# A change to a kernel

A Trainium2 kernel in raw Bass. Each change is traced through the code before it is run; then its result is given, and at the end why.

## The inputs

From the reference program:

~~~python
D_MODEL = 2048
BATCH = 1
SEQ = 256
DEPTH = 1
CHUNK = 64
Q_BLOCK = 128
FOX_HEADS = 8
FOX_HEAD_DIM = 128
FOX_WIDTH = FOX_HEADS * FOX_HEAD_DIM
HG_HEADS = 8
HG_KEY_DIM = 128
HG_VAL_DIM = 128
HG_KW = HG_HEADS * HG_KEY_DIM
HG_VW = HG_HEADS * HG_VAL_DIM
PEER_HEADS = 8
PEER_NKEYS = 128
PEER_EXPERTS = PEER_NKEYS * PEER_NKEYS
PEER_DKEY = 256
PEER_HALF = PEER_DKEY // 2
PEER_TOPK = 16
PEER_TOK_BLOCK = 128
EPS = 1e-6
SPLIT_SIZES = (FOX_WIDTH, FOX_WIDTH, FOX_WIDTH, FOX_HEADS,
               HG_KW, HG_KW, HG_VW, HG_VW,
               D_MODEL, D_MODEL)
N_IN = sum(SPLIT_SIZES)
kernel_name = "fox_hgrn2_peer_gated_hybrid"
_drawn_inputs = setup_inputs
def setup_inputs(seed: int = 0) -> dict:
    key = jax.random.key(seed)
    ks = jax.random.split(key, 16)
    f32 = jnp.float32
    nrm = lambda k, shape, s: (jax.random.normal(k, shape, f32) * s)
    return {
        "x": nrm(ks[0], (BATCH, SEQ, D_MODEL), 1.0),
        "norm1_g": 1.0 + nrm(ks[1], (DEPTH, D_MODEL), 0.02),
        "w_in": nrm(ks[2], (DEPTH, D_MODEL, N_IN), D_MODEL ** -0.5),
        "fox_f_bias": 2.0 + nrm(ks[3], (DEPTH, FOX_HEADS), 0.1),
        "hg_lb_logits": nrm(ks[4], (DEPTH + 1, HG_KW), 0.1),
        "hg_norm_g": 1.0 + nrm(ks[5], (DEPTH, HG_VW), 0.02),
        "w_a_up": nrm(ks[6], (DEPTH, FOX_WIDTH, D_MODEL), FOX_WIDTH ** -0.5),
        "w_b_up": nrm(ks[7], (DEPTH, HG_VW, D_MODEL), HG_VW ** -0.5),
        "w_o": nrm(ks[8], (DEPTH, D_MODEL, D_MODEL), D_MODEL ** -0.5),
        "norm2_g": 1.0 + nrm(ks[9], (DEPTH, D_MODEL), 0.02),
        "peer_wq": nrm(ks[10], (DEPTH, D_MODEL, PEER_HEADS * PEER_DKEY), D_MODEL ** -0.5),
        "peer_keys": nrm(ks[11], (DEPTH, PEER_HEADS, 2, PEER_NKEYS, PEER_HALF), PEER_HALF ** -0.5),
        "peer_u": nrm(ks[12], (DEPTH, PEER_EXPERTS, D_MODEL), D_MODEL ** -0.5),
        "peer_v": nrm(ks[13], (DEPTH, PEER_EXPERTS, D_MODEL), (PEER_HEADS * PEER_TOPK) ** -0.5),
        "norm_f_g": 1.0 + nrm(ks[14], (D_MODEL,), 0.02),
    }
def setup_inputs(seed=0):
    import zlib
    import numpy as np
    out = dict(_drawn_inputs(seed))
    spreads = {}
    factors = {'norm1_g': 4.518,
     'fox_f_bias': 3.882,
     'hg_lb_logits': 8.0,
     'hg_norm_g': 21.357,
     'norm2_g': 64.0,
     'norm_f_g': 7.763}
    for name, (base, spread) in spreads.items():
        noise = np.random.default_rng([zlib.crc32(name.encode()), seed]).standard_normal(out[name].shape)
        drawn = base * np.exp(spread * noise) if base else spread * noise
        out[name] = __import__('jax').numpy.asarray(drawn.astype(out[name].dtype))
    for name, factor in factors.items():
        out[name] = (out[name] * factor).astype(out[name].dtype)
    return out
~~~

## The kernel

This version passes the check below. Parts that the changes do not touch are left out, as marked.

~~~python
import numpy as np
import concourse.bass as bass
from concourse import mybir
from contextlib import ExitStack
P = 128
S = 256
NT = S // P
D = 2048
KD = D // P
H = 8
HW = H * P
GW = 512
# ... lines 13 to 15 left out
TOPK = 16
NSEL = H * TOPK
# ... lines 18 to 25 left out
def units_of(g):
    narrow = G_AUP <= g < G_GB or (G_GB <= g < G_WO and (g - G_GB) % 2)
    return (HW if narrow else D) // P // UK
UNIT0 = [sum(units_of(i) for i in range(g)) for g in range(G_END + 1)]
LEVELS = 8
MASKED = LEVELS - 1
SLOTS = 8
# ... lines 33 to 40 stand in the diff
VHALF = (slice(0, 768), slice(768, DW))
# ... lines 42 to 55 stand in the diff
    uses = [("vectors", 0)] + [(f"h{n}", n % 2) for n in range(4)]
    for lv in range(MASKED):
# ... lines 58 to 60 left out
    for pair in range(4):
# ... lines 62 to 70 left out
def use_number(name):
    half, count = half_of(name), 0
    for other, h in USES:
        count += h == half
# ... lines 75 to 98 stand in the diff
class Chain:
    def __init__(self, engine, sem):
        self.engine, self.sem, self.n, self.turn = engine, sem, 0, 0
    def link(self, instruction):
        self.n += 1
        instruction.then_inc(self.sem, 1)
        self.engine.wait_ge(self.sem, self.n + self.turn)
# ... lines 106 to 110 left out
def build(nc, x, norm1_g, w_in, fox_f_bias, hg_lb_logits, hg_norm_g, w_a_up, w_b_up, w_o, norm2_g,
          peer_wq, peer_keys, peer_u, v_gather, v_dense, norm_f_g, out):
    fp32, u32, f32r = mybir.dt.float32, mybir.dt.uint32, mybir.dt.float32r
    ALU, ACT, AX = mybir.AluOpType, mybir.ActivationFunctionType, mybir.AxisListType
# ... lines 115 to 125 left out
    with ctx:
        def sb(name, shape, dt=fp32):
            return ctx.enter_context(nc.sbuf_tensor(name, shape, dt))
        def sem(name):
            return ctx.enter_context(nc.semaphore(name))
        ident = sb("ident", [P, P])
# ... lines 132 to 134 left out
        wff = sb("wff", [P, KD, H])
# ... lines 136 to 142 left out
        gsum = sb("gsum", [P, 2, H])
# ... lines 144 to 146 left out
        def at(name, kib, shape, dt=fp32):
            return nc.alloc_sbuf_tensor_at(name, [P, *shape], dt, offset=arena_at + int(kib * 1024))
        X = at("X", 0, [NT, D])
# ... lines 150 to 154 left out
        slots = [at(f"slots{j}", kib, [D]) for j, kib in enumerate(ROW_AT)]
# ... lines 156 to 158 left out
        N1 = at("N1", 112, [NT, D])
# ... lines 160 to 162 left out
        h2T_lo = at("h2T_lo", 128, [KD, S], f32r)
        ya_hi = at("ya_hi", 128, [H, S], f32r)
        ya_lo = at("ya_lo", 136, [H, S], f32r)
        V1 = at("V1", 144, [NT * HW])
        T1 = at("T1", 152, [16 * S])
# ... lines 168 to 181 stand in the diff
            lo, room[0] = room[0], room[0] + int(np.prod(shape)) * 4
            assert room[0] <= 16 * 1024
            return nc.alloc_sbuf_tensor_at(name, [P, *shape], dt, offset=arena_at + 96 * 1024 + lo)
        hid_sum = fox_mask[:, :].rearrange("p (t k) -> p t k", t=NT)
# ... lines 186 to 192 stand in the diff
            assert spot[0] <= 12 * 1024
# ... lines 194 to 200 stand in the diff
        o_hg = Z1[:, 0:8 * S].rearrange("p (t f) -> p t f", t=NT)
        hg_v, hg_gate = N1[:, :, 0:HW], N1[:, :, HW:D]
        fqT = Z2[:, 0:8 * S].rearrange("p (h s) -> p h s", h=H)
        fkT = Z2[:, 8 * S:16 * S].rearrange("p (h s) -> p h s", h=H)
        pqT = T2[:, D:2 * D].rearrange("p (a u s) -> p a u s", a=2, s=S)
# ... lines 206 to 223 left out
        iota_p = ff_room[:, S:S + P]
        acc = ctx.enter_context(nc.psum_tensor("acc", [P, 2, 2 * GW], fp32))
        scr = ctx.enter_context(nc.psum_tensor("scr", [P, 2, 2 * GW], fp32))
        vbank = scr[:, 1, 0:GW]
        iota_ps, iota16_ps = vbank[:, 0:P], vbank[:, P:P + TOPK]
# ... lines 229 to 234 stand in the diff
        hi_ready, lo_ready = sem("hi_ready"), sem("lo_ready")
# ... lines 236 to 259 left out
        h_used = sem("h_used")
        shifted, gate_exp, expert_ready = sem("shifted"), sem("gate_exp"), sem("expert_ready")
        granted, granted_w = sem("granted"), sem("granted_w")
# ... lines 263 to 268 stand in the diff
            sem("a_one"), sem("a_dist"), [sem("a_ready0"), sem("a_ready1_pool"), sem("a_ready1_dve"), sem("a_ready1_act")], sem("b_hot_ready"), sem("hot_used"), sem("scattered"))
        start_landed = [sem(f"start_landed{j}") for j in range(CRING)]
# ... lines 271 to 277 left out
        def _(sp):
            sp.dma_start(vec[:, :], hg_lb_logits.rearrange("l (h p) -> (l h) p", p=P)).then_inc(vec_in, 16)
            for t in (1, 0):
                sp.dma_start(X[:, t, :], x_d[:, t, :]).then_inc(x_in[t], 16)
            sp.dma_start(gain1, norm1_g.partition_broadcast(P).rearrange("q l f -> q (l f)")).then_inc(gain1_in, 16)
            def load(src, cols, m, u, wait=True):
# ... lines 284 to 294 left out
            sp.dma_start(wff[:, :, :], w_in_d[:, :, COL_FF:COL_FF + H]).then_inc(small_in, 16)
            sp.dma_start(ff_bias[:, :], fox_f_bias.rearrange("l h -> h l")).then_inc(small_in, 16)
# ... lines 297 to 302 left out
            with sp.Fori(0, 4) as i:
                for m in range(units_of(G_GB)):
                    load(w_in_d, ds(COL_GB + i * GW, GW), m, UNIT0[G_GB] + m + 6 * i)
                for m in range(units_of(G_GB + 1)):
                    load(w_b_d, ds(i * GW, GW), m, UNIT0[G_GB + 1] + m + 6 * i)
            load_loop(G_WO, 4, w_o_d, 0)
# ... lines 309 to 317 stand in the diff
            for n in range(RAWS, BLOCKS):
                sp.wait_ge(v_ready, 2 * (n - RAWS) + 2)
                sp.sem_inc(granted_w, 1)
                load_v(n)
            for n in range(2 * NT):
                t, cols = n // 2, slice(n % 2 * D // 2, (n % 2 + 1) * D // 2)
                sp.wait_ge(y_ready, n + 1)
                sp.dma_start(out_d[:, t, cols], X[:, t, cols]).then_inc(out_done, 16)
            sp.wait_ge(out_done, 16 * 2 * NT)
        @block.gpsimd
        def _(pool):
# ... lines 329 to 358 left out
            for lv in range(LEVELS):
# ... lines 360 to 362 left out
                e_lo, e_up = halves(level[lv % 2], size)
# ... lines 364 to 376 left out
            pool.wait_ge(merged_split, 4)
# ... lines 378 to 385 stand in the diff
                    pool.wait_ge(group_done, G_END)
                if uses_before(q, j):
# ... lines 388 to 421 stand in the diff
                pool.sem_inc(granted, 1)
                pool.indirect_dma_start(starts[s % CRING][:, :], None, v_gather[:, :],
                                        bass.IndirectOffsetOnAxis(ap=expert[:, s // NSEL, s % NSEL:s % NSEL + 1], axis=0)
                                        ).then_inc(start_landed[s % CRING], 16)
        @block.scalar
        def _(act):
            a = nc.scalar
            def hi(g, m, i=0, per=0):
# ... lines 430 to 433 left out
                a.activation(w_hi[:, m % 2, :, :], raw[:, m % 2, :, :], ACT.Copy).then_inc(hi_ready, 1)
# ... lines 435 to 584 left out
            for t in range(NT):
                a.activation(N1[:, t, :], N1[:, t, :], ACT.Copy, scale=stat[:, 3, t:t + 1]).then_inc(h2_ready, 1)
            hi(G_WQ + 1, 2)
            hi(G_WQ + 1, 3)
# ... lines 589 to 634 stand in the diff
                last.then_inc(a_dist, 1)
# ... lines 636 to 681 stand in the diff
                act.wait_ge(v_landed[n % RAWS], 16 * (n // RAWS + 1))
                if n >= 2:
                    act.wait_ge(v_used, 2 * (n - 2) + 2)
# ... lines 685 to 691 stand in the diff
                act.wait_ge(squared, 1 + 4 * NT + n + 1)
# ... lines 693 to 695 left out
        def _(dve):
# ... lines 697 to 699 left out
            for free in (*acc_free, gb_used):
                dve.sem_inc(free, 1)
            for free in (hot_used, scattered):
                dve.sem_inc(free, 2)
# ... lines 704 to 757 left out
            def copy_group(g, to):
                dve.wait_ge(group_done, g + 1)
                src = acc[:, g % 2, :]
                if len(to.shape) == 3:
                    src = src.rearrange("p (t n) -> p t n", t=NT)
# ... lines 763 to 828 left out
            def place(lv):
# ... lines 830 to 837 left out
                for side in range(2):
                    half = scratch(f"{stem}{'ab'[side]}")
                    to = attn[:, side * H:(side + 1) * H, :]
# ... lines 841 to 1084 left out
            def select_part(t, pair, part):
                us, hs = slice(4 * pair, 4 * pair + 4), slice(2 * pair, 2 * pair + 2)
                ks = slice(2 * pair * TOPK, 2 * (pair + 1) * TOPK)
# ... lines 1088 to 1126 left out
                if part == 7:
# ... lines 1128 to 1130 left out
                    v.tensor_copy(expert[:, t, ks], flat).then_inc(expert_ready, 1)
# ... lines 1132 to 1134 left out
            def copy_q(n):
                copy_group(G_WQ + n, T2[:, D + n % 2 * 2 * GW:D + (n % 2 + 1) * 2 * GW])
                copied(G_WQ + n)
                dve.sem_inc(q_copied, 1)
            def copy_scores(n):
                half = scratch(f"score{n}")
                for t in range(NT):
                    link(v.tensor_scalar(scores[t][:, 4 * n:4 * n + 4, :],
                                         scr[:, half, t * GW:(t + 1) * GW].rearrange("p (u n) -> p u n", n=P),
                                         stat[:, 3, t:t + 1], None, ALU.mult))
# ... lines 1145 to 1154 stand in the diff
                                       ).then_inc(row_used[j], 1)
            lo(G_WQ + 1, 0)
# ... lines 1157 to 1186 left out
            copy_q(3)
            later_part(0)
# ... lines 1189 to 1201 stand in the diff
                    token = slice(n * SC + c, n * SC + c + 1)
# ... lines 1203 to 1241 stand in the diff
                        dot(q)
                    if q % FOUR == 1:
                        for n in parts(i):
# ... lines 1245 to 1273 stand in the diff
                dve.wait_ge(start_landed[s % CRING], 16 * (s // CRING + 1))
                if s:
                    dve.wait_ge(x_added, s)
                v.scalar_tensor_tensor(out=X[:, t, 0:CW], in0=starts[s % CRING][:, :], scalar=weight[:, t, k:k + 1],
                                       in1=X[:, t, 0:CW], op0=ALU.mult, op1=ALU.add).then_inc(x_added, 1)
            low_e(0)
            for n in range(BLOCKS):
                dve.wait_ge(v_hi_ready, n + 1)
                for c, cols in enumerate(VHALF):
                    if n:
                        dve.wait_ge(v_used, 2 * (n - 1) + c + 1)
                    v.tensor_tensor(v_lo[:, cols], v_raw[n % RAWS][:, cols], v_hi[:, n % 2, cols].bitcast(fp32),
                                    ALU.subtract).then_inc(v_ready, 1)
# ... lines 1287 to 1302 left out
        def _(pe):
            t_ = nc.tensor
# ... lines 1305 to 1310 left out
            def transposed_unit(g, m, src, i=0, per=0):
# ... lines 1312 to 1316 left out
                for k in range(UK):
                    kk = m * UK + k
                    for f in range(FB):
                        to, cols = acc[:, g % 2, f * S:(f + 1) * S], slice(f * P, (f + 1) * P)
# ... lines 1321 to 1327 left out
            def natural_unit(g, m, src, i=0, per=0):
# ... lines 1329 to 1333 left out
                for k in range(UK):
                    kk = m * UK + k
                    for t in range(NT):
                        to, cols = acc[:, g % 2, t * GW:(t + 1) * GW], slice(t * P, (t + 1) * P)
# ... lines 1338 to 1354 left out
            def transpose_norm(name, n):
                half = enter(name)
                for k in range(4):
                    for t in range(NT):
                        at0 = k * S + t * P
# ... lines 1360 to 1398 left out
            to = scr[0:H, half, 0:S]
# ... lines 1400 to 1418 left out
            def hg_output(t):
                half = enter(f"o{t}")
                for h in range(H):
                    to, cols = scr[:, half, h * P:(h + 1) * P], slice(h * P, (h + 1) * P)
# ... lines 1423 to 1431 left out
            def logits(pair):
                half = enter(f"qk{pair}")
                for b in range(2):
                    h = 2 * pair + b
                    for t in range(NT):
                        at0, width = b * GW + (0, P)[t], (t + 1) * P
                        to = scr[:, half, at0:at0 + width]
# ... lines 1439 to 1540 left out
            def turn_ij(t):
                if t:
                    pe.wait_ge(gateT_ready, t)
                pe.wait_ge(expert_ready, 4 * t + 4)
# ... lines 1545 to 1581 stand in the diff
                e_cols = slice(n % 2 * P, (n % 2 + 1) * P)
                for c in range(2):
                    pe.wait_ge(v_ready, 2 * n + c + 1)
                    for t in range(NT):
                        flat = (acc, scr)[t][:, :, :].rearrange("p a n -> p (a n)")
                        eh, el = e_hi[:, n // 2 % 2, t, e_cols], e_lo[:, n // 2 % 2, t, e_cols]
                        for at0, end in VPIECES[c]:
                            to, cols = flat[:, at0:end], slice(at0, end)
# ... lines 1590 to 1614 left out
~~~

## The check

Each version is built for the chip and then run in the instruction-level simulator with its race detector on. The run must end, and the outputs must be finite and agree with the reference within bounds. A version can fail by a data race, a semaphore race, a deadlock, NaN or inf, wrong values, a read of memory that it has not written, or a refusal by the build. The simulator fills memory that was never written with NaN and refuses most reads of bytes that still belong to an earlier tile. The race detector takes semaphore waits and drains, with what follows from them, as order. Queue order serves between TensorE's matmuls and transposes, except in the row-tile case below; on another engine it does not order a compute instruction's write after an earlier compute instruction's read, whatever the distance. It also counts as data races, when nothing orders them, two engines on one PSUM bank and 32-partition quadrant, reads included; two matmuls from different row tiles of one tiling mode into one bank and quadrant; and two Pool instructions in which different Q7 cores both read or both write the same 16 partitions, the cores being counted from each operand's start partition. A wait on an engine's compute instruction covers its earlier compute instructions. Most reads of SBUF or PSUM bytes last written under another tensor's name are refused, padding included.

## Change 1, to the kernel above

~~~diff
--- before.py
+++ after.py
@@ -33,8 +33,12 @@
 GATHERS = NT * NSEL
 FOUR = 4
 GROUPS = GATHERS // FOUR
-ROW_AT = (24, 152, 32, 40, 48, 56, 64, 72, 80, 88)
+ROW_AT = (24, 152, 32, 40, 48, 56, 64, 72, 80, 88, 112, 160, 188)
 LAST_TEN = 124
+LAST_EIGHT = 204
+LATE_ROWS = (6, 7, 8, 11, 12, 9, 10)
+PHASES = (0, NSEL, NSEL + NSEL // 2, GATHERS)
+HALF = P // 2
 SC = 4
 CW = 640
 DW = D - CW
@@ -42,14 +46,17 @@
 VPIECES = (((0, 512), (512, 768)), ((768, 1024), (1024, DW)))
 BLOCKS = P
 BATCHES = P // SC
+SCATTERS = NT * BATCHES
+IN_GATHERS = SCATTERS - BATCHES // 2
 CRING = 5
 RAWS = 3
 PIECES = 4
-SPREAD_FROM, SPREAD_TWICE = 35, 57
+SPREAD_FROM, SPREAD_TWICE = 35, 43
 IJ_GROUP = 45
 ACT_WEIGHTS = SPREAD_TWICE - SPREAD_FROM
-AHEAD_FROM = 47
-PLACES = 8
+AHEAD_FROM, AHEAD = 60, 2
+PLACE_AT = (109.5, 184, 160, 162, 164, 166, 188, 190, 192, 194)
+PLACES = len(PLACE_AT)
 NEG = -1.0e30
 TANH_A, TANH_B = 0.7978845608028654, 0.044715
 def scratch_uses():
@@ -75,24 +82,32 @@
         if other == name:
             return count
 def on_pool(q):
-    return q % FOUR == FOUR - 1 and FOUR <= q < GATHERS - 1
+    return q % FOUR == FOUR - 1 and FOUR <= q < GATHERS - 1 and q != NSEL - 1
+def phase_of(q):
+    return (q >= PHASES[1]) + (q >= PHASES[2])
 def buffer_of(q):
     if q < FOUR:
         return q
     if q < LAST_TEN:
         return (q - FOUR) % len(ROW_AT)
-    return 2 + (q - LAST_TEN) % SLOTS
+    if q < LAST_EIGHT:
+        return 2 + (q - LAST_TEN) % SLOTS
+    return LATE_ROWS[(q - LAST_EIGHT) % len(LATE_ROWS)]
 def uses_before(q, j):
     return sum(buffer_of(p) == j for p in range(q))
 def spread(g):
-    twice = 2 * max(0, g - SPREAD_TWICE)
-    first = max(0, min(g, SPREAD_TWICE) - SPREAD_FROM) + twice
-    return range(min(BATCHES, first), min(BATCHES, first + (g >= SPREAD_FROM) + (g >= SPREAD_TWICE)))
+    def until(g):
+        late = GROUPS - SPREAD_TWICE
+        return (max(0, min(g, SPREAD_TWICE) - SPREAD_FROM)
+                + max(0, g - SPREAD_TWICE) * (IN_GATHERS - SPREAD_TWICE + SPREAD_FROM) // late)
+    return range(until(g), until(g + 1))
+def weighted_first(n):
+    return n < IN_GATHERS and (n < ACT_WEIGHTS or n % 2 == 0)
 def parts(g):
     first = 3 + g + (g + 3) // 4
     return range(min(56, first), min(56, first + 1 + (g % 4 == 0)))
 def maker(n):
-    return "dve" if n % PLACES == 7 else "act" if n % PLACES == 3 else "pool"
+    return "act" if n < AHEAD or n == 12 else "dve" if n == 9 else "pool"
 def halves(a, size):
     blocks = a.rearrange("p (n u h) -> p n u h", u=2, h=size // 2)
     return blocks[:, :, 0, :], blocks[:, :, 1, :]
@@ -168,14 +183,13 @@
         T2 = at("T2", 168, [16 * S])
         A2 = at("A2", 184, [3 * HW])
         masks = at("masks", 196, [LEVELS, P])
-        weight_of1 = at("weight_of1", 32, [P, P])
-        weight_of = [[at(f"weight_of0_{q}", kib, [P // PIECES, P]) for q, kib in enumerate((16, 128, 144, 168))],
-                     [weight_of1[:, q * P // PIECES:(q + 1) * P // PIECES, :] for q in range(PIECES)]]
+        weight_of0 = [at(f"weight_of0_{q}", kib, [P // PIECES, P]) for q, kib in enumerate((16, 128, 144, 168))]
+        weight_of1 = at("weight_of1", 32, [2, P, HALF])
         v_raw = [at(f"v_raw{n}", kib, [DW]) for n, kib in enumerate((112, 117.5, 105))]
         v_hi, v_lo = at("v_hi", 184, [2, DW], f32r), at("v_lo", 160, [DW], f32r)
         e_hi, e_lo = at("e_hi", 97, [2, NT, 2 * P], f32r), at("e_lo", 101, [2, NT, 2 * P], f32r)
         gain_f = at("gain_f", 16, [D])
-        starts = [at(f"starts{n}", kib, [CW]) for n, kib in enumerate((123, 125.5, 195, 197.5, 165.5))]
+        starts = [at(f"starts{n}", kib, [CW]) for n, kib in enumerate((123, 125.5, 197.5, 195, 165.5))]
         ff_room = at("ff_room", 200, [2 * KB])
         room = [0]
         def carve(name, *shape, dt=fp32):
@@ -186,7 +200,7 @@
         weight, gate, hid = carve("weight", NT, NSEL), carve("gate", NSEL), carve("hid", 2, NSEL)
         ijT, gateT = carve("ijT", NT, 2, P), carve("gateT", NT, P)
         hot_a, hot_b = carve("hot_a", 2, SC, P), carve("hot_b", 2, SC, P)
-        hot_a1 = [at(f"hot_a1_{n}", kib, [SC, P]) for n, kib in enumerate((160, 162, 164, 166, 184, 188, 190, 192))]
+        hot_a1 = [at(f"hot_a1_{n}", kib, [SC, P]) for n, kib in enumerate(PLACE_AT)]
         spot = [0]
         def spare(name, *shape, dt=fp32):
             lo, spot[0] = spot[0], spot[0] + int(np.prod(shape)) * 4
@@ -194,7 +208,8 @@
             return nc.alloc_sbuf_tensor_at(name, [P, *shape], dt, offset=arena_at + 184 * 1024 + lo)
         topv, topf, topi = spare("topv", 16, TOPK), spare("topf", 16, TOPK), spare("topi", 16, TOPK, dt=u32)
         best = spare("best", NT, NSEL)
-        expert = at("expert", 200, [NT, NSEL], u32)
+        expert, expert_twice = at("expert", 200, [NT, NSEL], u32), at("expert_twice", 201.5, [2, HALF], u32)
+        turned = wff[:, :, :].rearrange("p k h -> p (k h)")
         bpos, bposf, rest = spare("bpos", 3, NSEL, dt=u32), spare("bposf", 3, NSEL), spare("rest", 2 * P)
         ij = spare("ij", NT, 2, NSEL)
         q_hg, k_hg = Z1[:, 0:8 * S], Z1[:, 8 * S:16 * S]
@@ -229,6 +244,7 @@
         topf_ps = vbank[:, 144:208].rearrange("p (h c k) -> p h c k", h=2, c=2)
         top_second = vbank[:, 208:240].rearrange("p (h k) -> p h k", h=2)
         bpos_ps = vbank[:, 240:304].bitcast(u32).rearrange("p (c m) -> p c m", c=2)
+        hid_ps = scr[:, 0, 2 * P:3 * P]
         ij_ps, expert_ps = vbank[:, 304:336], vbank[:, 336:368]
         x_in, gain1_in, vec_in, small_in = [sem("x_in0"), sem("x_in1")], sem("gain1_in"), sem("vec_in"), sem("small_in")
         raw_landed = [sem("raw_landed0"), sem("raw_landed1")]
@@ -263,6 +279,7 @@
         row_landed = [sem(f"row_landed{j}") for j in range(len(ROW_AT))]
         row_used = [sem(f"row_used{j}") for j in range(len(ROW_AT))]
         h2_rows, product_ready = sem("h2_rows"), sem("product_ready")
+        experts_in, rows_in, hid_landed = sem("experts_in"), sem("rows_in"), sem("hid_landed")
         tanh_in, tanh_ready, weight_ready = sem("tanh_in"), sem("tanh_ready"), sem("weight_ready")
         ij_landed, ij_ready, gate_landed, gateT_ready = sem("ij_landed"), sem("ij_ready"), sem("gate_landed"), sem("gateT_ready")
         a_one, a_dist, a_ready, b_hot_ready, hot_used, scattered = (
@@ -309,9 +326,26 @@
             load_loop(G_WQ, 4, wq_d, 0)
             def load_v(n):
                 sp.dma_start(v_raw[n % RAWS][:, :], v_dense[:, n, :]).then_inc(v_landed[n % RAWS], 16)
+            def double_experts(pair):
+                sp.wait_ge(expert_ready, 4 + pair + 1)
+                ks = slice(2 * pair * TOPK, 2 * (pair + 1) * TOPK)
+                cs = slice(pair * TOPK, (pair + 1) * TOPK)
+                for u in range(2):
+                    for r in range(2):
+                        sp.dma_start(expert_twice[r * HALF:(r + 1) * HALF, u, cs].rearrange("p (h k) -> p h k", h=2),
+                                     expert[u * HALF:(u + 1) * HALF, 1, ks].rearrange(
+                                         "p (h r k) -> p h r k", h=2, r=2)[:, :, r, :]).then_inc(experts_in, 16)
+            double_experts(0)
+            double_experts(1)
+            sp.wait_ge(product_ready, sum(map(on_pool, range(NSEL))))
+            for r in range(2):
+                sp.dma_start(N1[r * HALF:(r + 1) * HALF, 0, :], N1[0:HALF, 1, :]).then_inc(rows_in, 16)
+            sp.wait_ge(rows_in, 32)
+            sp.dma_start(N1[0:HALF, 1, :], N1[HALF:P, 1, :]).then_inc(rows_in, 16)
+            double_experts(2)
+            double_experts(3)
             sp.wait_ge(h_used, 1)
             load_v(0)
-            sp.wait_ge(h_used, 2)
             load_v(1)
             sp.wait_ge(scattered, 2 + NT * P // SC)
             load_v(2)
@@ -378,8 +412,15 @@
             pool.dma_start(gain2, norm2_g.partition_broadcast(P).rearrange("q l f -> q (l f)")).then_inc(gain2_in, 16)
             def gather(q):
                 t, k, j = q // NSEL, q % NSEL, buffer_of(q)
-                if k % (2 * TOPK) == 0:
+                index = expert_twice[:, k // HALF, k % HALF:k % HALF + 1] if t else expert[:, 0, k:k + 1]
+                if t == 0 and k % (2 * TOPK) == 0:
                     pool.wait_ge(expert_ready, q // (2 * TOPK) + 1)
+                if t and k < HALF and k % TOPK == 0:
+                    pool.wait_ge(experts_in, 64 * (k // TOPK + 1))
+                if j == 10 and not uses_before(q, j):
+                    pool.wait_ge(product_ready, sum(map(on_pool, range(PHASES[2]))))
+                if j == 12 and not uses_before(q, j):
+                    pool.wait_ge(ij_ready, NT)
                 if q == 0:
                     pool.wait_ge(group_done, G_WQ)
                 if q == 2 * FOUR:
@@ -388,34 +429,40 @@
                     pool.wait_ge(row_used[j], uses_before(q, j))
                 pool.sem_inc(granted, 1)
                 pool.indirect_dma_start(slots[j][:, :], None, u_rows,
-                                        bass.IndirectOffsetOnAxis(ap=expert[:, t, k:k + 1], axis=0)
+                                        bass.IndirectOffsetOnAxis(ap=index, axis=0)
                                         ).then_inc(row_landed[j], 16)
             def product(q):
                 j = buffer_of(q)
                 pool.wait_ge(row_landed[j], 16 * (uses_before(q, j) + 1))
-                g.tensor_tensor(slots[j][:, :], slots[j][:, :], N1[:, q // NSEL, :], ALU.mult).then_inc(product_ready, 1)
+                if q >= NSEL:
+                    pool.wait_ge(rows_in, (32, 48)[phase_of(q) - 1])
+                g.tensor_tensor(slots[j][:, :], slots[j][:, :], N1[:, phase_of(q) // 2, :], ALU.mult
+                                ).then_inc(product_ready, 1)
             pool.wait_ge(h2_ready, NT)
             for n in range(GROUPS):
                 for q in range(FOUR * n, FOUR * n + FOUR):
                     gather(q)
                 if on_pool(FOUR * n - 1):
                     product(FOUR * n - 1)
-            pool.wait_ge(ij_ready, 2)
-            for n in range(PLACES, BATCHES):
+            for j in (11, 12):
+                pool.wait_ge(row_used[j], uses_before(GATHERS, j))
+            for n in range(AHEAD, BATCHES // 2):
                 if maker(n) == "pool":
-                    pool.wait_ge(hot_used, 2 + BATCHES + n - PLACES + 1)
+                    if n >= PLACES:
+                        pool.wait_ge(hot_used, 2 + IN_GATHERS + n - PLACES + 1)
                     pool.sem_inc(granted, 1)
                     for c in range(SC):
-                        last = g.tensor_scalar(hot_a1[n % PLACES][:, c, :], iota_p, ijT[:, 1, 0, n * SC + c:n * SC + c + 1],
+                        token = HALF + n * SC + c
+                        last = g.tensor_scalar(hot_a1[n % PLACES][:, c, :], iota_p, ijT[:, 1, 0, token:token + 1],
                                                None, ALU.is_equal)
                     last.then_inc(a_ready[1], 1)
-            pool.wait_ge(h_used, 2)
+            pool.wait_ge(h_used, 1)
             for s in range(NT * NSEL):
                 if s == NSEL:
                     pool.wait_ge(v_used, 2 * P // PIECES)
                     pool.dma_start(gain_f[:, :], norm_f_g.rearrange("(l f) -> l f", l=1).partition_broadcast(P)
                                    .rearrange("q l f -> q (l f)")).then_inc(gain_f_in, 16)
-                if s == CRING - 1:
+                if s == CRING - 2:
                     pool.wait_ge(scattered, 2 + NT * P // SC)
                 if s >= CRING:
                     pool.wait_ge(x_added, s - CRING + 1)
@@ -589,46 +636,47 @@
             with act.Fori(0, 2) as i:
                 for m in range(4):
                     hi(G_WQ + 2, m, i, 4)
-            def rows_to_psum(t):
+            def rows_to_psum(phase):
                 act.wait_ge(h2_ready, NT)
-                if t:
-                    for q in range(NSEL - SLOTS, NSEL):
+                if phase:
+                    act.wait_ge(rows_in, (32, 48)[phase - 1])
+                    for q in range(PHASES[phase] - SLOTS, PHASES[phase]):
                         if not on_pool(q):
                             act.wait_ge(row_used[buffer_of(q)], uses_before(q + 1, buffer_of(q)))
                 for half in range(2):
-                    if t == 0:
+                    if phase == 0:
                         act.wait_ge(acc_free[half], 1 + G_END // 2)
-                    a.activation(acc[:, half, :], N1[:, t, half * 2 * GW:(half + 1) * 2 * GW], ACT.Copy
+                    a.activation(acc[:, half, :], N1[:, phase // 2, half * 2 * GW:(half + 1) * 2 * GW], ACT.Copy
                                  ).then_inc(h2_rows, 1)
             def sum_product(q):
                 act.wait_ge(product_ready, sum(map(on_pool, range(q + 1))))
                 row = slots[buffer_of(q)][:, :]
                 a.activation(row, row, ACT.Copy, accum_out=hid_sum[:, q // NSEL, q % NSEL:q % NSEL + 1]
                              ).then_inc(row_used[buffer_of(q)], 1)
-            def weight_curves(t):
-                act.wait_ge(shifted, t + 1)
-                a.activation(gate[:, :], gate[:, :], ACT.Exp).then_inc(gate_exp, 1)
-                act.wait_ge(tanh_in, t + 1)
+            def weight_curves(w):
+                if w < NT:
+                    act.wait_ge(shifted, w + 1)
+                    a.activation(gate[:, :], gate[:, :], ACT.Exp).then_inc(gate_exp, 1)
+                act.wait_ge(tanh_in, w + 1)
                 a.activation(hid[:, 0, :], hid[:, 0, :], ACT.Tanh).then_inc(tanh_ready, 1)
-            def scatter_out(t, n):
-                act.wait_ge(hot_used, 2 + t * BATCHES + n + 1)
-                src = scr[:, n % 2, SC * P:2 * SC * P].rearrange("p (s a) -> p s a", a=P)
-                tokens = slice(n * SC, (n + 1) * SC)
-                if t:
-                    a.activation(weight_of1[:, :, tokens].rearrange("p a s -> p s a"), src, ACT.Copy
+            def scatter_out(m):
+                act.wait_ge(hot_used, 2 + m + 1)
+                src = scr[:, m % 2, SC * P:2 * SC * P].rearrange("p (s a) -> p s a", a=P)
+                if m >= BATCHES:
+                    if m == BATCHES:
+                        for j in range(2, 6):
+                            act.wait_ge(row_used[j], uses_before(GATHERS, j))
+                    u, at0 = divmod((m - BATCHES) * SC, HALF)
+                    a.activation(weight_of1[:, u, :, at0:at0 + SC].rearrange("p a s -> p s a"), src, ACT.Copy
                                  ).then_inc(scattered, 1)
                     return
                 for q in range(PIECES):
                     w = P // PIECES
-                    to = weight_of[t][q][:, :, tokens].rearrange("p a s -> p s a")
+                    to = weight_of0[q][:, :, m * SC:(m + 1) * SC].rearrange("p a s -> p s a")
                     last = a.activation(to, src[:, :, q * w:(q + 1) * w], ACT.Copy)
                 last.then_inc(scattered, 1)
-            def hot_first(t, n):
-                if t == 0:
-                    act.wait_ge(hot_used, 1 + n)
-                elif n >= PLACES:
-                    act.wait_ge(hot_used, 2 + BATCHES + n - PLACES + 1)
-                to = hot_a1[n % PLACES][:, :, :] if t else hot_a[:, n % 2, :, :]
+            def one_hots(to, m, last_ready):
+                t, n = divmod(m, BATCHES)
                 for c in range(SC):
                     last = a.activation(to[:, c, :], iota_p, ACT.Abs, scale=-1.0,
                                         bias=ijT[:, t, 0, n * SC + c:n * SC + c + 1])
@@ -636,46 +684,60 @@
                 made[0] += 1
                 act.wait_ge(a_dist, made[0])
                 last = a.activation(to, to, ACT.Relu, scale=-1.0, bias=1.0)
-                if t == 0 and n < ACT_WEIGHTS:
+                if weighted_first(m):
                     last.then_inc(a_one, 1)
-                    act.wait_ge(a_one, n + 1)
+                    weighed[0] += 1
+                    act.wait_ge(a_one, weighed[0])
                     for c in range(SC):
                         last = a.activation(to[:, c, :], to[:, c, :], ACT.Copy,
-                                            scale=gateT[:, 0, n * SC + c:n * SC + c + 1])
-                last.then_inc(a_ready[3 if t else 0], 1)
-            made = [0]
+                                            scale=gateT[:, t, n * SC + c:n * SC + c + 1])
+                last.then_inc(last_ready, 1)
+            def hot_first(m):
+                if m == BATCHES:
+                    act.wait_ge(gateT_ready, 2)
+                act.wait_ge(hot_used, 1 + m)
+                one_hots(hot_a[:, m % 2, :, :], m, a_ready[0])
+            def hot_late(n):
+                if n >= PLACES:
+                    act.wait_ge(hot_used, 2 + IN_GATHERS + n - PLACES + 1)
+                one_hots(hot_a1[n % PLACES][:, :, :], IN_GATHERS + n, a_ready[3])
+            made, weighed = [0], [0]
             rows_to_psum(0)
             for i in range(GROUPS):
                 if i == GROUPS // 2 - 1:
                     rows_to_psum(1)
+                if i == PHASES[2] // FOUR:
+                    rows_to_psum(2)
                 if on_pool(FOUR * i + FOUR - 1):
                     sum_product(FOUR * i + FOUR - 1)
-                if i == GROUPS // 2 + 1:
-                    weight_curves(0)
+                for w in range(NT):
+                    if i == PHASES[w + 1] // FOUR + 1:
+                        weight_curves(w)
                 if i == SPREAD_FROM:
                     act.wait_ge(gateT_ready, 1)
-                    hot_first(0, 0)
-                for n in spread(i):
-                    if n + 1 < BATCHES:
-                        hot_first(0, n + 1)
-                    scatter_out(0, n)
+                    hot_first(0)
+                for m in spread(i):
+                    if m + 1 < IN_GATHERS:
+                        hot_first(m + 1)
+                    scatter_out(m)
                 if i == AHEAD_FROM:
                     act.wait_ge(ij_ready, 2)
-                if AHEAD_FROM <= i < AHEAD_FROM + PLACES:
-                    hot_first(1, i - AHEAD_FROM)
-            weight_curves(1)
-            for n in range(BATCHES):
-                if n + 6 < BATCHES and n + 6 >= PLACES and maker(n + 6) == "act":
-                    hot_first(1, n + 6)
-                scatter_out(1, n)
+                if AHEAD_FROM <= i < AHEAD_FROM + AHEAD:
+                    hot_late(i - AHEAD_FROM)
+            weight_curves(2)
+            for n in range(BATCHES // 2):
+                if AHEAD <= n + 4 < BATCHES // 2 and maker(n + 4) == "act":
+                    hot_late(n + 4)
+                scatter_out(IN_GATHERS + n)
             act.wait_ge(scattered, 2 + NT * P // SC)
             def high_e(pair):
                 if pair >= 2:
                     act.wait_ge(v_used, 4 * pair - 4)
                 q, at0 = 2 * pair // (P // PIECES), 2 * pair % (P // PIECES)
-                for t in range(NT):
-                    last = a.activation(e_hi[:, pair % 2, t, :],
-                                        weight_of[t][q][:, at0:at0 + 2, :].rearrange("p a s -> p (a s)"), ACT.Copy)
+                a.activation(e_hi[:, pair % 2, 0, :],
+                             weight_of0[q][:, at0:at0 + 2, :].rearrange("p a s -> p (a s)"), ACT.Copy)
+                last = a.activation(e_hi[:, pair % 2, 1, :].rearrange("p (a u s) -> p u a s", a=2, u=2),
+                                    weight_of1[:, :, 2 * pair:2 * pair + 2, :], ACT.Copy)
                 last.then_inc(e_hi_ready, 1)
             high_e(0)
             for n in range(BLOCKS):
@@ -685,7 +747,7 @@
                 a.activation(v_hi[:, n % 2, :], v_raw[n % RAWS][:, :], ACT.Copy).then_inc(v_hi_ready, 1)
                 if n % 2 and n + 1 < BLOCKS:
                     high_e((n + 1) // 2)
-            junk = weight_of[1][0][:, :, :].rearrange("p a s -> p (a s)")[:, 0:D]
+            junk = weight_of1[:, 0, :, :].rearrange("p a s -> p (a s)")[:, 0:D]
             for n in range(NT):
                 act.wait_ge(y_summed, n + 1)
                 a.activation(junk, X[:, n, :], ACT.Square, accum_out=stat[:, 0, n:n + 1]).then_inc(squared, 1)
@@ -1145,10 +1207,14 @@
                 dve.sem_inc(scr_free[half], 1)
             def dot(q):
                 t, k, j = q // NSEL, q % NSEL, buffer_of(q)
-                row = N1[:, t, :]
-                if q >= FOUR and k >= 2:
-                    dve.wait_ge(h2_rows, 2 * t + 2)
+                phase = phase_of(q)
+                if q >= FOUR and q - PHASES[phase] >= 2:
+                    dve.wait_ge(h2_rows, 2 * phase + 2)
                     row = acc[:, :, :].rearrange("p a n -> p (a n)")
+                else:
+                    if phase:
+                        dve.wait_ge(rows_in, (32, 48)[phase - 1])
+                    row = N1[:, phase // 2, :]
                 dve.wait_ge(row_landed[j], 16 * (uses_before(q, j) + 1))
                 v.scalar_tensor_tensor(out=slots[j][:, :], in0=slots[j][:, :], scalar=1.0, in1=row,
                                        op0=ALU.mult, op1=ALU.mult, accum_out=hid_sum[:, t, k:k + 1]
@@ -1189,13 +1255,16 @@
             later_part(1)
             copy_scores(3)
             v.tensor_copy(iota_ps, iota_p)
+            v.tensor_copy(turned[:, 0:HALF], ident[:, HALF:P])
+            v.tensor_copy(turned[:, HALF:P], ident[:, 0:HALF])
             link(v.tensor_copy(iota16_ps, iota16[:, :]))
             later_part(2)
-            def hot_second(t, n):
-                dve.wait_ge(hot_used, t * BATCHES + 1 + n)
-                if t == 0 and n < ACT_WEIGHTS:
+            def hot_second(m):
+                t, n = divmod(m, BATCHES)
+                dve.wait_ge(hot_used, 1 + m)
+                if weighted_first(m):
                     v.tensor_tensor(hot_b[:, n % 2, :, :], iota_ps.unsqueeze(1).to_broadcast([P, SC, P]),
-                                    ijT[:, 0, 1, n * SC:(n + 1) * SC].unsqueeze(2).to_broadcast([P, SC, P]),
+                                    ijT[:, t, 1, n * SC:(n + 1) * SC].unsqueeze(2).to_broadcast([P, SC, P]),
                                     ALU.is_equal).then_inc(b_hot_ready, 1)
                     return
                 for c in range(SC):
@@ -1203,39 +1272,49 @@
                     last = v.tensor_scalar(hot_b[:, n % 2, c, :], iota_ps, ijT[:, t, 1, token], gateT[:, t, token],
                                            ALU.is_equal, ALU.mult)
                 last.then_inc(b_hot_ready, 1)
-            def hot_first(n):
-                dve.wait_ge(hot_used, 2 + BATCHES + n - PLACES + 1)
+            def hot_late(n):
+                if n >= PLACES:
+                    dve.wait_ge(hot_used, 2 + IN_GATHERS + n - PLACES + 1)
+                tokens = slice(HALF + n * SC, HALF + (n + 1) * SC)
                 v.tensor_tensor(hot_a1[n % PLACES][:, :, :], iota_ps.unsqueeze(1).to_broadcast([P, SC, P]),
-                                ijT[:, 1, 0, n * SC:(n + 1) * SC].unsqueeze(2).to_broadcast([P, SC, P]),
+                                ijT[:, 1, 0, tokens].unsqueeze(2).to_broadcast([P, SC, P]),
                                 ALU.is_equal).then_inc(a_ready[2], 1)
-            def weights(t):
+            def weights(w):
+                t = min(w, 1)
                 for j in range(len(ROW_AT)):
-                    dve.wait_ge(row_used[j], uses_before((t + 1) * NSEL, j))
-                g3 = gate[:, :].rearrange("p (h k) -> p h k", h=H)
-                b3 = best[:, t, :].rearrange("p (h k) -> p h k", h=H)
-                v.tensor_tensor(g3, b3, b3[:, :, 0:1].to_broadcast([P, H, TOPK]), ALU.subtract).then_inc(shifted, 1)
-                dve.wait_ge(gate_exp, t + 1)
-                link(v.tensor_reduce(gsum[:, 0, :], g3, AX.X, ALU.add))
-                link(v.reciprocal(gsum[:, 1, :], gsum[:, 0, :]))
-                link(v.tensor_tensor(g3, g3, gsum[:, 1, :].unsqueeze(2).to_broadcast([P, H, TOPK]), ALU.mult))
-                z, w = hid_sum[:, t, :], hid[:, 0, :]
-                link(v.tensor_tensor(w, z, z, ALU.mult))
-                link(v.tensor_scalar(w, w, TANH_A * TANH_B, TANH_A, ALU.mult, ALU.add))
-                v.tensor_tensor(w, w, z, ALU.mult).then_inc(tanh_in, 1)
-                dve.wait_ge(tanh_ready, t + 1)
-                link(v.scalar_tensor_tensor(out=hid[:, 1, :], in0=w, scalar=1.0, in1=z, op0=ALU.add, op1=ALU.mult))
+                    if uses_before(PHASES[w + 1], j):
+                        dve.wait_ge(row_used[j], uses_before(PHASES[w + 1], j))
+                if w < NT:
+                    g3 = gate[:, :].rearrange("p (h k) -> p h k", h=H)
+                    b3 = best[:, t, :].rearrange("p (h k) -> p h k", h=H)
+                    v.tensor_tensor(g3, b3, b3[:, :, 0:1].to_broadcast([P, H, TOPK]), ALU.subtract).then_inc(shifted, 1)
+                    dve.wait_ge(gate_exp, w + 1)
+                    link(v.tensor_reduce(gsum[:, 0, :], g3, AX.X, ALU.add))
+                    link(v.reciprocal(gsum[:, 1, :], gsum[:, 0, :]))
+                    link(v.tensor_tensor(g3, g3, gsum[:, 1, :].unsqueeze(2).to_broadcast([P, H, TOPK]), ALU.mult))
+                z, h = hid_sum[:, 0, :], hid[:, 0, :]
+                if w:
+                    dve.wait_ge(hid_landed, w)
+                    z = hid[:, 1, :]
+                    link(v.tensor_copy(z, hid_ps))
+                link(v.tensor_tensor(h, z, z, ALU.mult))
+                link(v.tensor_scalar(h, h, TANH_A * TANH_B, TANH_A, ALU.mult, ALU.add))
+                v.tensor_tensor(h, h, z, ALU.mult).then_inc(tanh_in, 1)
+                dve.wait_ge(tanh_ready, w + 1)
+                link(v.scalar_tensor_tensor(out=hid[:, 1, :], in0=h, scalar=1.0, in1=z, op0=ALU.add, op1=ALU.mult))
                 v.scalar_tensor_tensor(out=weight[:, t, :], in0=hid[:, 1, :], scalar=0.5, in1=gate[:, :],
                                        op0=ALU.mult, op1=ALU.mult).then_inc(weight_ready, 1)
-                dve.wait_ge(weight_ready, t + 1)
+                dve.wait_ge(weight_ready, w + 1)
             def copy_ij(t):
                 dve.wait_ge(ij_landed, t + 1)
                 v.tensor_copy(ijT[:, t, :, :], scr[:, 0, 0:2 * P].rearrange("p (c s) -> p c s", c=2)
                               ).then_inc(ij_ready, 1)
                 dve.wait_ge(ij_ready, t + 1)
-            def copy_gate(t):
-                dve.wait_ge(gate_landed, t + 1)
-                v.tensor_copy(gateT[:, t, :], scr[:, 0, 0:P]).then_inc(gateT_ready, 1)
-                dve.wait_ge(gateT_ready, t + 1)
+            def copy_gate(w):
+                dve.wait_ge(gate_landed, w + 1)
+                tokens = slice(HALF if w == 2 else 0, P)
+                v.tensor_copy(gateT[:, min(w, 1), tokens], scr[:, 0, tokens]).then_inc(gateT_ready, 1)
+                dve.wait_ge(gateT_ready, w + 1)
             for i in range(GROUPS):
                 for q in range(FOUR * i, FOUR * i + FOUR):
                     if q >= FOUR and not on_pool(q):
@@ -1245,29 +1324,33 @@
                             later_part(n)
                 if i == GROUPS // 2 - 1:
                     copy_ij(0)
-                if i == GROUPS // 2 + 1:
-                    weights(0)
-                    dve.sem_inc(h_used, 1)
-                if i == GROUPS // 2 + 2:
-                    copy_gate(0)
+                for w in range(NT):
+                    if i == PHASES[w + 1] // FOUR + 1:
+                        weights(w)
+                    if i == PHASES[w + 1] // FOUR + 2:
+                        copy_gate(w)
                 if i == IJ_GROUP:
                     copy_ij(1)
-                for n in spread(i):
-                    hot_second(0, n)
-            weights(1)
+                for m in spread(i):
+                    hot_second(m)
+            weights(2)
             dve.sem_inc(h_used, 1)
-            copy_gate(1)
-            for n in range(BATCHES):
-                if n + 6 < BATCHES and n + 6 >= PLACES and maker(n + 6) == "dve":
-                    hot_first(n + 6)
-                hot_second(1, n)
+            copy_gate(2)
+            for n in range(BATCHES // 2):
+                if n + 4 < BATCHES // 2 and maker(n + 4) == "dve":
+                    hot_late(n + 4)
+                hot_second(IN_GATHERS + n)
             def low_e(pair):
                 dve.wait_ge(e_hi_ready, pair + 1)
                 q, at0 = 2 * pair // (P // PIECES), 2 * pair % (P // PIECES)
-                for t in range(NT):
-                    last = v.tensor_tensor(e_lo[:, pair % 2, t, :],
-                                           weight_of[t][q][:, at0:at0 + 2, :].rearrange("p a s -> p (a s)"),
-                                           e_hi[:, pair % 2, t, :].bitcast(fp32), ALU.subtract)
+                v.tensor_tensor(e_lo[:, pair % 2, 0, :],
+                                weight_of0[q][:, at0:at0 + 2, :].rearrange("p a s -> p (a s)"),
+                                e_hi[:, pair % 2, 0, :].bitcast(fp32), ALU.subtract)
+                blocks = "p (a u s) -> p u a s"
+                last = v.tensor_tensor(e_lo[:, pair % 2, 1, :].rearrange(blocks, a=2, u=2),
+                                       weight_of1[:, :, 2 * pair:2 * pair + 2, :],
+                                       e_hi[:, pair % 2, 1, :].bitcast(fp32).rearrange(blocks, a=2, u=2),
+                                       ALU.subtract)
                 last.then_inc(e_ready, 1)
             def add_start(s):
                 t, k = s // NSEL, s % NSEL
@@ -1545,37 +1628,54 @@
                 for c in range(2):
                     last = t_.transpose(scr[:, 0, c * P:(c + 1) * P], ij[:, t, c, :], ident[:, :])
                 last.then_inc(ij_landed, 1)
-            def turn_gate(t):
-                pe.wait_ge(ij_ready, t + 1)
-                pe.wait_ge(weight_ready, t + 1)
-                t_.transpose(scr[:, 0, 0:P], weight[:, t, :], ident[:, :]).then_inc(gate_landed, 1)
-            def scatter(t, n):
-                pe.wait_ge(scattered, t * BATCHES + 1 + n)
-                if t == 0:
-                    pe.wait_ge(a_ready[0], n + 1)
-                elif n < PLACES:
-                    pe.wait_ge(a_ready[3], n + 1)
+            def turn_gate(w):
+                pe.wait_ge(ij_ready, min(w, 1) + 1)
+                pe.wait_ge(weight_ready, w + 1)
+                t_.transpose(scr[:, 0, 0:P], weight[:, min(w, 1), :], ident[:, :]).then_inc(gate_landed, 1)
+            def fold_hid(w):
+                pe.wait_ge(ij_ready, NT)
+                pe.wait_ge(gateT_ready, w)
+                for j in range(len(ROW_AT)):
+                    if uses_before(PHASES[w + 1], j):
+                        pe.wait_ge(row_used[j], uses_before(PHASES[w + 1], j))
+                for r in range(2):
+                    rows = slice(r * HALF, (r + 1) * HALF)
+                    to = hid_ps.rearrange("p (h r k) -> p h r k", h=H, r=2)[:, :, r, :]
+                    for u in range(w):
+                        last = t_.matmul(to, (ident if u == r else turned)[rows, :],
+                                         hid_sum[rows, 1, u * HALF:(u + 1) * HALF].rearrange("p (h k) -> p h k", h=H),
+                                         start=u == 0, stop=u == w - 1)
+                last.then_inc(hid_landed, 1)
+            def scatter(m):
+                pe.wait_ge(scattered, 1 + m)
+                n = m - IN_GATHERS
+                if m < IN_GATHERS:
+                    pe.wait_ge(a_ready[0], m + 1)
                 else:
                     by = maker(n)
-                    earlier = sum(maker(m) == by for m in range(PLACES, n + 1))
-                    pe.wait_ge(a_ready[("pool", "dve", "act").index(by) + 1], earlier + (PLACES if by == "act" else 0))
-                pe.wait_ge(b_hot_ready, t * BATCHES + 1 + n)
+                    pe.wait_ge(a_ready[("pool", "dve", "act").index(by) + 1],
+                               sum(maker(e) == by for e in range(n + 1)))
+                pe.wait_ge(b_hot_ready, 1 + m)
                 for c in range(SC):
-                    last = t_.matmul(scr[:, n % 2, (SC + c) * P:(SC + c + 1) * P], hot_b[:, n % 2, c, :],
-                                     hot_a1[n % PLACES][:, c, :] if t else hot_a[:, n % 2, c, :],
+                    last = t_.matmul(scr[:, m % 2, (SC + c) * P:(SC + c + 1) * P], hot_b[:, m % 2, c, :],
+                                     hot_a[:, m % 2, c, :] if m < IN_GATHERS else hot_a1[n % PLACES][:, c, :],
                                      start=True, stop=True)
                 last.then_inc(hot_used, 1)
             pe.wait_ge(scr_free[0], use_number("score2"))
             pe.wait_ge(scr_free[1], use_number("score3"))
             turn_ij(0)
             turn_gate(0)
-            for n in range(BATCHES):
-                if n == spread(IJ_GROUP)[0]:
+            for m in range(IN_GATHERS):
+                if m == spread(IJ_GROUP)[0]:
                     turn_ij(1)
-                scatter(0, n)
-            turn_gate(1)
-            for n in range(BATCHES):
-                scatter(1, n)
+                if m == spread(PHASES[2] // FOUR + 1)[0]:
+                    fold_hid(1)
+                    turn_gate(1)
+                scatter(m)
+            fold_hid(2)
+            turn_gate(2)
+            for m in range(IN_GATHERS, SCATTERS):
+                scatter(m)
             pe.wait_ge(scattered, 2 + NT * P // SC)
             for n in range(BLOCKS):
                 pe.wait_ge(e_ready, n // 2 + 1)
~~~

### Trace

1. Hunks in order.
- Constants: `ROW_AT` grows from 10 to 13 entries (new at 112, 160, 188 KiB). `LAST_EIGHT`, `LATE_ROWS`, `PHASES = (0, 128, 192, 256)`, `HALF = 64`, `SCATTERS = 64` and `IN_GATHERS = 48` are new. `PLACE_AT` has 10 places.
- Helpers: `on_pool` drops q = 127. `buffer_of` gains a last stage, and `spread` and `maker` are rewritten.
- Allocation: `weight_of1` becomes `[2, P, HALF]`, and `starts`, `hot_a1`, `expert_twice`, `turned` and `hid_ps` are placed.
- Semaphores: `experts_in`, `rows_in`, `hid_landed`, plus three more each of `row_landed` and `row_used`.
- SP: `double_experts`, three copies of `N1` halves, one `h_used` wait fewer.
- Pool: `gather` picks its index and waits by slot, `product` waits `rows_in`, one-hots are made for 14 of the last 16 batches at most.
- ACT: three row phases, `scatter_out(m)`, `hot_late`, `high_e` in two shapes.
- DVE: `dot` by phase, `turned` copies, `weights(w)` in three parts.
- PE: `fold_hid`, `turn_gate(w)`, `scatter(m)`.

2. New addresses. The first carve is `weight`: 1 KiB from 96. Then `gate` 0.5, `hid` 1, `ijT` 2, `gateT` 1, `hot_a` 4, `hot_b` 4, in all 13.5 KiB, ending at 109.5. `hot_a1[0]` starts at 109.5 and ends at 111.5, below `N1` at 112. Does `expert_twice` hit `iota_p`? `iota_p` is `ff_room[:, S:S + P]`, bytes 1024 to 1536 past 200 KiB, so 201 to 201.5. `expert_twice` takes 512 bytes from 201.5. They only touch.

3. Slot addresses. Slot 10 at 112 to 120 is exactly `N1[:, 0, :]`, the rows that phases 0 and 1 read (`N1[:, phase_of(q) // 2, :]`). Slot 11 at 160 is the upper half of `T1`. Slot 12 at 188 lies in the spare room with the selection's work arrays. All three can be used only late. The code says so: `if j == 10 and not uses_before(q, j): pool.wait_ge(product_ready, sum(map(on_pool, range(PHASES[2]))))` and `if j == 12 ...: pool.wait_ge(ij_ready, NT)`.

4. Question: which q first takes each of these slots? `buffer_of` by hand:
- q = 0..3 gives 0..3.
- q from 4 to 123: `return (q - FOUR) % len(ROW_AT)`, an unchanged line, but `len(ROW_AT)` is now 13. q = 4 gives 0, q = 13 gives 9, q = 14 gives 10, q = 15 gives 11, q = 16 gives 12, q = 17 gives 0.
- q from 124 to 203: `2 + (q - 124) % 8`, slots 2 to 9.
- q from 204: `LATE_ROWS`, so q = 207 gives 11, 208 gives 12 and 210 gives 10.
The first use of slot 10 is therefore q = 14, not 210.

5. Pool's stream to q = 14. The loop `for n in range(GROUPS)` issues the gathers 4n to 4n+3, then `if on_pool(FOUR * n - 1): product(FOUR * n - 1)`.
- n = 0: gathers 0..3; `on_pool(-1)` is false since -1 is below FOUR.
- n = 1: gathers 4..7; `on_pool(3)` is false.
- n = 2: gathers 8..11, slots 4..7; `product(7)`, slot 3. `product_ready` becomes 1.
- n = 3: gather 12 takes slot 8, gather 13 slot 9, both with their `row_used` conditions for earlier uses as before. Gather 14: t = 0, k = 14, j = 10. `uses_before(14, 10)` is 0, since no p below 14 maps to 10. The guard fires.

6. The value waited for: `on_pool` over q < 192. q = 7, 11, ..., 191 is (191 - 7) / 4 + 1 = 47 values; q = 127 is excluded, leaving 46. Pool waits `product_ready` >= 46 while it holds at most 1.

7. Question: can anyone else raise `product_ready`? Its only printed increment is `.then_inc(product_ready, 1)` inside Pool's own `product`. ACT's `sum_product` waits on it and increments `row_used`. `product(11)`, the next one, stands after gather 15 in Pool's program order, behind the blocked wait. No other engine's printed code adds to it. The 46 needs 45 more products that all follow this wait on the same queue. The cycle is Pool on itself.

8. Would a left-out line in the gather change this? The diff's guards are printed whole, and j comes from `buffer_of(q)` at the top. The gap after `if q == 2 * FOUR:` comes later and concerns q = 8. It cannot undo a wait already issued.

9. The rest then stops. DVE's `dot(14)` waits `row_landed[10]` >= 16, which only the gather raises. `later_part` calls stand among those dots, so expert selection for t = 1 stops too. SP sits at `double_experts` or at `product_ready`. ACT sits at `sum_product(11)`, waiting for `product_ready` 2. PE waits for `ij` work. Even past slot 10, q = 16 would wait `ij_ready` >= 2, and `copy_ij(1)` is at group 45: a second cycle of the same origin.

10. Anything failing sooner? DVE's two `turned` copies write `wff`, whose last readers are ACT's copy to `wff_hi` and DVE's subtraction to `wff_lo`; their ordering is in left-out lines, but DVE has copied many later PE groups by then. `turned` is a view of `wff`, so no foreign name is read. The first gathers use slots 0 to 9 just as in the passing version, because q - 4 < 10 gives the same result under 10 and 13. Semaphores grow by 9; the total is not printed.

11. PSUM in `fold_hid`: r = 0 with u = 0 uses partitions 0..63 as stationary rows, r = 1 uses 64..127. Both write all output partitions of `scr[:, 0, 256:384]`, one bank, from different row tiles with no wait between. The Trainium skill's PSUM page says two TensorE writes from different row tiles into one bank and quadrant collide. That is a likely data race, but PE reaches it only after `scatter` work that depends on gather groups past 35, which never come.

12. `weight_of1[:, 0]` covers 32 to 64, slots 2 to 5; `scatter_out` at m = 32 waits their final `row_used` counts. Slots 2 to 5 have their last use at or below q = 203, so that is well placed. `scatter_out` for m >= 48 writes 64 to 96 after `weight_curves(2)`, which follows DVE's waits on all slots. These close.

13. `h_used` is now raised once and every printed wait asks 1. `s == CRING - 2` guards `starts[3]` at 195, which shares bytes with `hot_a1[9]` at 194 to 196. Both hold.

14. Weighing. The wait at gather 14 is certain on every schedule and comes before the possible row-tile race in `fold_hid`. The cause is `% len(ROW_AT)` taking the three late slots into the early rotation while their guards wait for late work. The forecast is a deadlock, with Pool stopped at its fifteenth gather.

Verdict before the run: it deadlocks (chance of passing: 3 in 100).

### Result

The version deadlocked.

~~~text
DeadlockException: Deadlock detected!
simulate(): machine quiescent with 23 timeline(s) still parked — deadlock:
  core 0 I-1115: parked on SemWait { wait: SyncWait { sync_type: semaphore, id: 209, ant_name: Some("product_ready"), wait_mode: sem_ge_imm, wait_value: Some(46), wait_reg: None }, receive_overhead_ns: 8 }
  core 0 I-15505: parked on SemWait { wait: SyncWait { sync_type: semaphore, id: 179, ant_name: Some("expert_ready"), wait_mode: sem_ge_imm, wait_value: Some(4), wait_reg: None }, receive_overhead_ns: 29 }
  core 0 I-4418: parked on SemWait { wait: SyncWait { sync_type: semaphore, id: 209, ant_name: Some("product_ready"), wait_mode: sem_ge_imm, wait_value: Some(2), wait_reg: None }, receive_overhead_ns: 8 }
[cut]
~~~

## Trying a fix

Step 4 found this fault. The parked wait for `product_ready` 46 is Pool's guard before gather 14, the wait for 2 is ACT's `sum_product(11)`, and `expert_ready` 4 starves behind them. The first rotation must keep ten slots, so that 10 to 12 wait for `LATE_ROWS`. The message is cut.

~~~diff
--- before.py
+++ after.py
@@ -90,5 +90,5 @@
         return q
     if q < LAST_TEN:
-        return (q - FOUR) % len(ROW_AT)
+        return (q - FOUR) % (SLOTS + 2)
     if q < LAST_EIGHT:
         return 2 + (q - LAST_TEN) % SLOTS
~~~

Slots 11, 12 and 10 now start at q = 207, 208 and 210, after `ij_ready` 2 and product 46, so the deadlock should go. Two hidden faults probably show: pairs of `double_experts` share `experts_in` while Pool waits for partial counts, and `fold_hid` writes one bank from two row tiles without a wait. They weigh heavily against a pass. Chance of passing: 7 in 100.

The patched version failed with a semaphore race.

~~~text
SemaphoreRace: Pool (I-1747) waits for semaphore $210 experts_in >= 64, which can be met by SP (I-563) (incremented it to 16), SP (I-564) (incremented it to 32), SP (I-565) (incremented it to 48), SP (I-566) (incremented it to 64) and also by SP (I-568) (incremented it to 80), SP (I-569) (incremented it to 96), SP (I-570) (incremented it to 112), SP (I-571) (incremented it to 128): on hardware the wait may pass after either.
~~~

### A second try, on top of the first

The first try held: the deadlock is gone, and a fault that it hid shows. Each `double_experts` starts four DMAs of 16. SP I-563 to I-566 are pair 0 and count to 64; I-568 to I-571 are pair 1 and count to 128. SP never waits on `experts_in` between pairs, so Pool's wait for 64 may pass with part of pair 0 missing. SP must wait for 64 * (pair + 1) after each pair; later increments then follow the counted ones. The wait for 64 where it stands in `gather` does not order SP's DMAs of pair 1. Step 11 found one more missing wait: `fold_hid` writes one bank from row tiles 0 and 64. `hid_landed` can count both halves, PE waiting for the first and DVE for 2 * w.

~~~diff
--- before.py
+++ after.py
@@ -336,4 +336,5 @@
                                      expert[u * HALF:(u + 1) * HALF, 1, ks].rearrange(
                                          "p (h r k) -> p h r k", h=2, r=2)[:, :, r, :]).then_inc(experts_in, 16)
+                sp.wait_ge(experts_in, 64 * (pair + 1))
             double_experts(0)
             double_experts(1)
@@ -1295,5 +1296,5 @@
                 z, h = hid_sum[:, 0, :], hid[:, 0, :]
                 if w:
-                    dve.wait_ge(hid_landed, w)
+                    dve.wait_ge(hid_landed, 2 * w)
                     z = hid[:, 1, :]
                     link(v.tensor_copy(z, hid_ps))
@@ -1641,4 +1642,6 @@
                 for r in range(2):
                     rows = slice(r * HALF, (r + 1) * HALF)
+                    if r:
+                        pe.wait_ge(hid_landed, 2 * w - 1)
                     to = hid_ps.rearrange("p (h r k) -> p h r k", h=H, r=2)[:, :, r, :]
                     for u in range(w):
@@ -1646,5 +1649,5 @@
                                          hid_sum[rows, 1, u * HALF:(u + 1) * HALF].rearrange("p (h k) -> p h k", h=H),
                                          start=u == 0, stop=u == w - 1)
-                last.then_inc(hid_landed, 1)
+                    last.then_inc(hid_landed, 1)
             def scatter(m):
                 pe.wait_ge(scattered, 1 + m)
~~~

Each pair's increments now follow the counted ones, and SP waits only for its own DMAs, so no cycle arises. In `fold_hid` PE waits for counts 1 and 3, DVE for 2 and 4; `gateT_ready` puts the second call after DVE's first wait. Slot handovers and one-hot counts close by hand. Late overlaps that rest on left-out lines remain the main risk. Chance of passing: 76 in 100.

The patched version passed the check.

The pass confirms the ordered `experts_in` counts; the patched version was not run on a chip. The `fold_hid` hunk was not tested alone. The patch cures the faults but gives up overlap between pairs' copies, and its last wait, for 256, orders nothing needed.

"Slots 11, 12 and 10 now start": slot 11 has no guard on its first use. "SP must wait": one semaphore per pair would also serve.

## Why change 1 failed

A queue cannot pass a wait whose increments come only from its own later instructions; the code shows this. Before the change the modulo was right because `ROW_AT` had ten entries. The skill's page on hangs names an unsatisfiable wait as a cause, so a chip would hang too (not run).

The second rule: an increment that a wait does not count but that can help to meet it must be ordered after that wait or after the counted increments. Pairs in flight together on one semaphore met neither condition.

The trace in hindsight. The forecast was right, by the right cause. Steps 4 to 7 decided it.

Step 3, "The code says so": guards are printed for slots 10 and 12 only; slot 11 has none. Step 14's "their guards" repeats this. Step 5, "their `row_used` conditions for earlier uses": slots 8 and 9 have no earlier use at q = 12 and 13. Step 8, "The gap after `if q == 2 * FOUR:`": there is no gap, as the kernel listing prints the two lines that follow, `pool.wait_ge(group_done, G_END)` and `if uses_before(q, j):`; the step's conclusion stands. Step 9, "or at `product_ready`": `double_experts(0)` needs `expert_ready` 5, and the message shows it below 4, so SP had not passed that call.

Step 11's row-tile race was real by the PSUM page, though no run showed it; the patched version orders the two halves through `hid_landed`. The trace missed the shared `experts_in`, which the first try's run reported. Step 10 leaned on left-out lines for `wff`.

To carry over. When a change lengthens a list of buffers, recompute every modulo over its length and find the first use of each new buffer. Then check that any first-use wait on it can be met by work issued before it on that queue or by another engine whose own waits do not need later work of that queue. Where several DMAs share a semaphore, check that no later one can fill a count that a wait means for an earlier one.
